# A change to a kernel

A Trainium2 kernel in Tile for eight cores. Each change is traced through the code before it is run; then its result is given, and at the end why.

## The inputs

From the reference program:

~~~python
D_MODEL = 1024
BATCH = 1
SEQ = 512
DEPTH = 2
HEAD_DIM = 64
MIX_WIDTH = D_MODEL
ATT_Q_HEADS = (MIX_WIDTH // 2) // HEAD_DIM
ATT_KV_HEADS = 2
ATT_GROUP = ATT_Q_HEADS // ATT_KV_HEADS
ATT_WIDTH = ATT_Q_HEADS * HEAD_DIM
ATT_KV_WIDTH = ATT_KV_HEADS * HEAD_DIM
WINDOW = 128
BLOCK = 128
RWKV_HEADS = (MIX_WIDTH // 4) // HEAD_DIM
RWKV_WIDTH = RWKV_HEADS * HEAD_DIM
DECAY_LORA = 64
ICLR_LORA = 64
GATE_LORA = 128
RWKV_GN_EPS = 64e-5
CONV_WIDTH = MIX_WIDTH - ATT_WIDTH - RWKV_WIDTH
CONV_K = 3
ATT_PROJ_WIDTH = ATT_WIDTH + 2 * ATT_KV_WIDTH
RWKV_SIZES = (RWKV_WIDTH, RWKV_WIDTH, RWKV_WIDTH, DECAY_LORA, ICLR_LORA, GATE_LORA)
RWKV_PROJ_WIDTH = 3 * RWKV_WIDTH + DECAY_LORA + ICLR_LORA + GATE_LORA
CONV_PROJ_WIDTH = 3 * CONV_WIDTH
PROJ_WIDTH = ATT_PROJ_WIDTH + RWKV_PROJ_WIDTH + CONV_PROJ_WIDTH
D_FF = 2816
N_MOD = 9
EPS = 1e-6
kernel_name = "hymba_style_hybrid_swa_rwkv7_shortconv_macaron_adaln"
_drawn_inputs = setup_float32
def setup_float32(seed: int = 0) -> dict:
    key = jax.random.key(0)
    ks = iter(jax.random.split(key, 32))
    nrm = lambda shape, s: jax.random.normal(next(ks), shape, jnp.float32) * s
    L, D = DEPTH, D_MODEL
    return {
        'x': nrm((BATCH, SEQ, D), 1.0),
        'c': nrm((BATCH, D), 1.0),
        'w_ada': nrm((L, D, N_MOD * D), 0.1 * D ** -0.5),
        'b_ada': nrm((L, N_MOD * D), 0.01),
        'g_ffn1': 1.0 + nrm((L, D), 0.05),
        'w_ffn1_in': nrm((L, D, 2 * D_FF), D ** -0.5),
        'w_ffn1_out': nrm((L, D_FF, D), D_FF ** -0.5),
        'g_mix': 1.0 + nrm((L, D), 0.05),
        'w_mix_in': nrm((L, D, PROJ_WIDTH), D ** -0.5),
        'w_mix_out': nrm((L, MIX_WIDTH, D), MIX_WIDTH ** -0.5),
        'att_q_gain': 1.0 + nrm((L, HEAD_DIM), 0.05),
        'att_k_gain': 1.0 + nrm((L, HEAD_DIM), 0.05),
        'att_sinks': nrm((L, ATT_Q_HEADS), 1.0),
        'rwkv_mu': jax.random.uniform(next(ks), (L, RWKV_PROJ_WIDTH), jnp.float32),
        'rwkv_w0': jax.random.uniform(next(ks), (L, RWKV_WIDTH), jnp.float32, -6.0, -1.0),
        'rwkv_w_w2': nrm((L, DECAY_LORA, RWKV_WIDTH), 0.1 * DECAY_LORA ** -0.5),
        'rwkv_a0': nrm((L, RWKV_WIDTH), 0.1),
        'rwkv_a_w2': nrm((L, ICLR_LORA, RWKV_WIDTH), 0.1 * ICLR_LORA ** -0.5),
        'rwkv_g_w2': nrm((L, GATE_LORA, RWKV_WIDTH), GATE_LORA ** -0.5),
        'rwkv_k_k': 1.0 + nrm((L, RWKV_WIDTH), 0.1),
        'rwkv_k_a': 1.0 + nrm((L, RWKV_WIDTH), 0.1),
        'rwkv_r_k': nrm((L, RWKV_HEADS, HEAD_DIM), 0.1),
        'rwkv_gn_w': 1.0 + nrm((L, RWKV_WIDTH), 0.05),
        'rwkv_gn_b': nrm((L, RWKV_WIDTH), 0.01),
        'conv_w': nrm((L, CONV_K, CONV_WIDTH), CONV_K ** -0.5),
        'g_ffn2': 1.0 + nrm((L, D), 0.05),
        'w_ffn2_in': nrm((L, D, 2 * D_FF), D ** -0.5),
        'w_ffn2_out': nrm((L, D_FF, D), D_FF ** -0.5),
    }
def setup_float32(seed=0):
    import zlib
    import numpy as np
    out = dict(_drawn_inputs(seed))
    spreads = {}
    factors = {'att_q_gain': 6.777,
     'att_k_gain': 7.327,
     'att_sinks': 12.419,
     'rwkv_w_w2': 8.0,
     'rwkv_a0': 3.526,
     'rwkv_a_w2': 3.645,
     'rwkv_gn_w': 3.338,
     'rwkv_gn_b': 8.0}
    for name, (base, spread) in spreads.items():
        noise = np.random.default_rng([zlib.crc32(name.encode()), seed]).standard_normal(out[name].shape)
        drawn = base * np.exp(spread * noise) if base else spread * noise
        out[name] = __import__('jax').numpy.asarray(drawn.astype(out[name].dtype))
    for name, factor in factors.items():
        out[name] = (out[name] * factor).astype(out[name].dtype)
    return out
def setup_inputs():
    return {k: jnp.asarray(v).astype(jnp.bfloat16) for k, v in setup_float32(0).items()}
~~~

## The kernel

This version passes the check below.

~~~python
from concourse import mybir
import concourse.bass as bass
from concourse.masks import make_identity
BF = mybir.dt.bfloat16
F32 = mybir.dt.float32
FH = mybir.dt.float16
I32 = mybir.dt.int32
ALU = mybir.AluOpType
AF = mybir.ActivationFunctionType
EPS = 1e-6
GN_EPS = 64e-5
NEG = -1e30
E05 = 0.6065306597126334
RSK, RS1, RS0 = 7.091169937227611, -3.334380736793054, 4.997306299611438
NP = 4
TOK = 512 // NP
OWN = TOK // 8
WB = 2
def input_shard_spec():
    return {}
def kernel(tc, ins, outs):
    nc = tc.nc
    V, S, T, Pl = nc.vector, nc.scalar, nc.tensor, nc.gpsimd
    r = nc.sync.partition_id()
    ra = nc.scalar.partition_id()
    head = r // 2
    kvh = r // 4
    oth = r + 1 - 2 * (r % 2)
    ds = bass.ds
    SYNC = mybir.DependencyInfo(mybir.DependencyClass.Sync, mybir.DependencyReason.DATA)
    hist = []
    small = []
    limit = [800000]
    def load(dst, src, nbytes, after=None):
        if not nbytes and after is None:
            nc.scalar.dma_start(dst, src)
            return
        i = nc.sync.dma_start(dst, src)
        for q in small[:2]:
            nc.sync.dma_start(*q)
        del small[:2]
        if after:
            tc.add_manual_dep(i.ins, after.ins.name, SYNC, reason="window")
        tot = 0
        for (j, b) in reversed(hist):
            tot += b
            if tot >= limit[0]:
                tc.add_manual_dep(i.ins, j.ins.name, SYNC, reason="pace")
                break
        hist.append((i, nbytes))
    import contextlib
    st = contextlib.ExitStack()
    with st, tc.block(name="body", schedule_with_timeline_sim=True):
        wp = st.enter_context(tc.sbuf_pool(name="wts", bufs=1))
        wp2 = st.enter_context(tc.sbuf_pool(name="wts2", bufs=2))
        cp = st.enter_context(tc.sbuf_pool(name="consts", bufs=1))
        wk = st.enter_context(tc.sbuf_pool(name="work", bufs=WB))
        ps2 = st.enter_context(tc.psum_pool(name="ps2", bufs=2))
        ps1 = st.enter_context(tc.psum_pool(name="ps1", bufs=1))
        def bank(tag, dt=F32, n=512):
            return (ps1 if tag in ("mm", "at") else ps2).tile([128, n], dt, name=tag)
        def wv(name, l):
            return ins[name][l].rearrange("(kt p) c -> p kt c", p=128)
        fin, fout, wmi, wmo = {}, {}, {}, {}
        def load_ffn_in(l, f, after=None):
            fin[l, f] = wp2.tile([128, 8, 704], BF, name="fin")
            wi = wv(f"w_ffn{f}_in", l)
            for k in range(2):
                for g in range(2):
                    load(fin[l, f][:, 4 * k:4 * k + 4, g * 352:(g + 1) * 352], wi[:, 4 * k:4 * k + 4, ds(r * 352 + g * 2816, 352)], 360448, after)
        def load_ffn_out(l, f, after=None):
            w = ins[f"w_ffn{f}_out"]
            fout[l, f] = wp2.tile([128, 3, 1024], BF, name="fout")
            for a in range(2):
                load(fout[l, f][:, a, :], w[l, ds(r * 352 + 128 * a, 128), :], 262144, after)
            Pl.memset(fout[l, f][0:32, 2, :], 0.0)
            load(fout[l, f][32:128, 2, :], w[l, ds(r * 352 + 256, 96), :], 196608, after)
        def load_mix(l, after=None):
            w = wmi[l] = wp.tile([128, 8, 736], BF, name=f"wmi{l}")
            s = wv("w_mix_in", l)
            def piece(dst, n, off):
                load(w[:, :, dst:dst + n], s[:, :, off if isinstance(off, slice) else ds(off, n)], 2048 * n * (2 if n < 256 else 1), after)
            piece(128, 64, head * 64 + 1024)
            piece(192, 64, head * 64 + 768)
            piece(256, 256, slice(1536, 1792))
            piece(512, 64, kvh * 64 + 640)
            piece(576, 32, r * 32 + 1280)
            piece(608, 32, oth * 32 + 1280)
            piece(0, 64, r * 64)
            piece(64, 64, kvh * 64 + 512)
            piece(640, 32, r * 32 + 1792)
            piece(672, 32, r * 32 + 2048)
            piece(704, 32, r * 32 + 2304)
            o = wmo[l] = wp.tile([128, 1024], BF, name=f"wmo{l}")
            load(o[0:64, :], ins["w_mix_out"][l, ds(r * 64, 64), :], 131072, after)
            load(o[64:96, :], ins["w_mix_out"][l, ds(r * 32 + 512, 32), :], 65536, after)
            load(o[96:128, :], ins["w_mix_out"][l, ds(r * 32 + 768, 32), :], 65536, after)
        vrow1 = cp.tile([128, 128], BF, name="vrow1")
        vrow2 = cp.tile([72, 128], BF, name="vrow2")
        vrow3 = cp.tile([32, 128], BF, name="vrow3")
        Pl.memset(vrow3[:], 0.0)
        kp = lambda ap: ap.rearrange("l (k p) -> (l k) p", p=128)
        warm = cp.tile([128, 1], F32, name="warm")
        V.memset(warm[:], 0.0)
        S.activation(warm[:], warm[:], AF.Tanh)
        crow = cp.tile([8, 128], BF, name="crow")
        nc.sync.dma_start(crow[:], kp(ins["c"][:, :]))
        wada = [wp.tile([128, 8, 1152], BF, name="wada")]
        for k in range(2):
            load(wada[0][:, 4 * k:4 * k + 4, 0:384], wv("w_ada", 0)[:, 4 * k:4 * k + 4, ds(r * 384, 384)], 393216)
        xo = wk.tile([128, 1024], BF, name="ho")
        for p in range(NP):
            load(xo[p * OWN:(p + 1) * OWN, :], ins["x"][0, ds(ra * OWN + p * TOK, OWN), :], 0)
        small.append((vrow1[0:8, :], kp(ins["c"][:, :])))
        small.append((vrow1[8:24, :], kp(ins["g_ffn1"][:, :])))
        small.append((vrow1[56:128, :], kp(ins["b_ada"][0:1, :])))
        small.append((vrow1[24:40, :], kp(ins["g_mix"][:, :])))
        small.append((vrow1[40:56, :], kp(ins["g_ffn2"][:, :])))
        mu = ins["rwkv_mu"]
        small.append((vrow3[0:2, 0:64], mu[:, ds(head * 64 + 256, 64)]))
        small.append((vrow3[0:2, 64:128], mu[:, ds(head * 64, 64)]))
        small.append((vrow3[2:4, :], mu[:, 768:896]))
        small.append((vrow3[4:6, :], mu[:, 896:1024]))
        small.append((vrow3[6:8, 64:96], mu[:, ds(r * 32 + 512, 32)]))
        small.append((vrow3[6:8, 96:128], mu[:, ds(oth * 32 + 512, 32)]))
        small.append((vrow3[8:10, 0:64], ins["rwkv_w0"][:, ds(head * 64, 64)]))
        small.append((vrow3[8:10, 64:128], ins["rwkv_a0"][:, ds(head * 64, 64)]))
        small.append((vrow3[10:12, 0:64], ins["rwkv_k_k"][:, ds(head * 64, 64)]))
        small.append((vrow3[12:14, 0:64], ins["rwkv_k_a"][:, ds(head * 64, 64)]))
        small.append((vrow3[14:16, 0:64], ins["rwkv_r_k"].rearrange("l h d -> l (h d)")[:, ds(head * 64, 64)]))
        small.append((vrow3[16:18, 0:32], ins["rwkv_gn_w"][:, ds(r * 32, 32)]))
        small.append((vrow3[18:20, 0:32], ins["rwkv_gn_b"][:, ds(r * 32, 32)]))
        small.append((vrow3[20:26, 0:32], ins["conv_w"].rearrange("l k c -> (l k) c")[:, ds(r * 32, 32)]))
        small.append((vrow3[26:28, 0:64], ins["att_q_gain"][:, :]))
        small.append((vrow3[28:30, 0:64], ins["att_k_gain"][:, :]))
        sinkb = cp.tile([128, 2], BF, name="sinkb")
        small.append((sinkb[:], ins["att_sinks"][:, ds(r, 1)].rearrange("l o -> o l").to_broadcast([128, 2])))
        w3 = cp.tile([128, 2, 128], BF, name="w3")
        V.memset(w3[:], 0.0)
        small.append((w3[0:64, :, 0:64], ins["rwkv_w_w2"].rearrange("l k c -> k l c")[:, :, ds(head * 64, 64)]))
        small.append((w3[64:128, :, 64:128], ins["rwkv_a_w2"].rearrange("l k c -> k l c")[:, :, ds(head * 64, 64)]))
        wg2 = cp.tile([128, 2, 32], BF, name="wg2")
        small.append((wg2[:], ins["rwkv_g_w2"].rearrange("l k c -> k l c")[:, :, ds(r * 32, 32)]))
        load_ffn_in(0, 1)
        load_ffn_out(0, 1)
        for k in range(4):
            load(wada[0][:, 2 * k:2 * k + 2, 384:1152], wv("w_ada", 0)[:, 2 * k:2 * k + 2, ds(r * 768 + 3072, 768)], 393216)
        load_mix(0)
        def load_later(after):
            load(vrow2[:], kp(ins["b_ada"][1:2, :]), 0, after)
            load_ffn_in(0, 2, after)
            load_ffn_out(0, 2, after)
            wada.append(wp.tile([128, 8, 1152], BF, name="wada"))
            for q in range(4):
                load(wada[1][:, 2 * q:2 * q + 2, :], wv("w_ada", 1)[:, 2 * q:2 * q + 2, ds(r * 1152, 1152)], 589824, after)
            load_ffn_in(1, 1, after)
            load_ffn_out(1, 1, after)
            load_mix(1, after)
        ident = cp.tile([128, 128], BF, name="ident")
        make_identity(nc, ident[:])
        identh = cp.tile([128, 128], FH, name="identh")
        V.tensor_copy(identh[:], ident[:])
        identf = cp.tile([128, 128], F32, name="identf")
        V.tensor_copy(identf[:], ident[:])
        nident = cp.tile([64, 64], BF, name="nident")
        V.tensor_scalar(nident[:], ident[0:64, 0:64], -1.0, None, op0=ALU.mult)
        onesD = cp.tile([128, 128], BF, name="onesD")
        V.memset(onesD[:], 1.0 / 1024.0)
        ones1 = cp.tile([128, 64], BF, name="ones1")
        V.memset(ones1[:], 1.0)
        onesf = cp.tile([128, 128], F32, name="onesf")
        V.memset(onesf[:], 1.0)
        blk2 = cp.tile([128, 2], BF, name="blk2")
        V.memset(blk2[:], 0.0)
        V.memset(blk2[0:64, 0:1], 1.0 / 64.0)
        V.memset(blk2[64:128, 1:2], 1.0 / 64.0)
        zcol = cp.tile([128, 4], F32, name="zcol")
        V.memset(zcol[:], 0.0)
        maskS = cp.tile([128, 256], BF, name="maskS")
        Pl.memset(maskS[:], 0.0)
        Pl.affine_select(out=maskS[:, 0:128], in_=maskS[:, 0:128], pattern=[[1, 128]], compare_op=ALU.is_gt,
                         fill=NEG, base=0, channel_multiplier=-1)
        Pl.affine_select(out=maskS[:, 128:256], in_=maskS[:, 128:256], pattern=[[-1, 128]], compare_op=ALU.is_ge,
                         fill=NEG, base=0, channel_multiplier=1)
        maskA = cp.tile([128, 256], F32, name="maskA")
        Pl.memset(maskA[:, 0:128], -1.0)
        Pl.memset(maskA[:, 128:256], 1.0)
        Pl.affine_select(out=maskA[:, 0:128], in_=maskA[:, 0:128], pattern=[[1, 128]], compare_op=ALU.is_gt,
                         fill=0.0, base=0, channel_multiplier=-1)
        Pl.affine_select(out=maskA[:, 128:256], in_=maskA[:, 128:256], pattern=[[1, 128]], compare_op=ALU.is_ge,
                         fill=0.0, base=0, channel_multiplier=-1)
        Pl.memset(maskA[0:64, 64:128], 0.0)
        Pl.memset(maskA[0:64, 192:256], 0.0)
        scm = cp.tile([64, 256], F32, name="scm")
        V.memset(scm[:], 1.0)
        for q in range(4):
            V.memset(scm[:, 64 * q:64 * q + 1], 0.0)
        bk2 = [cp.tile([128, 2, 2, 128], FH, name=f"bk2_{p}") for p in range(2)]
        for p in range(2):
            Pl.memset(bk2[p][:], 0.0)
        eps65 = cp.tile([64, 2, 4, 65], F32, name="eP65")
        V.memset(eps65[:], 1.0)
        mhalf = cp.tile([128, 1], F32, name="mhalf")
        V.memset(mhalf[:], -0.5)
        def rsqrt(x, shape, nm):
            sl = (slice(0, shape[0]),) + tuple(slice(0, s) for s in shape[1:])
            y = wk.tile([128] + shape[1:], F32, name=f"rsy_{nm}")[sl]
            t = wk.tile([128] + shape[1:], F32, name=f"rst_{nm}")[sl]
            if nm in ('g0', 'g1'):
                Pl.tensor_tensor(y, x, mhalf[sl[0]].to_broadcast(shape), op=ALU.pow)
                return y
            ti = wk.tile([128] + shape[1:], I32, name=f"rsi_{nm}")[sl]
            V.tensor_scalar(ti, x.bitcast(I32), 1, None, op0=ALU.arith_shift_right)
            V.tensor_scalar(y.bitcast(I32), ti, -1.0, 1597463007.0, op0=ALU.mult, op1=ALU.add)
            V.tensor_tensor(t, y, y, op=ALU.mult)
            V.tensor_tensor(t, t, x, op=ALU.mult)
            V.scalar_tensor_tensor(t, t, RS1, t, op0=ALU.add, op1=ALU.mult)
            V.scalar_tensor_tensor(y, t, RS0, y, op0=ALU.add, op1=ALU.mult)
            return y
        cT = cp.tile([128, 8], BF, name="cT")
        cth = cp.tile([128, 8], F32, name="cth")
        pcr = bank("at", BF, 1024)
        T.transpose(pcr[:, 0:8], crow[:], ident[0:8, 0:8])
        ccol = cp.tile([128, 8], F32, name="ccol")
        V.tensor_copy(ccol[:], pcr[:, 0:8])
        S.activation(cth[:], ccol[:], AF.Tanh, scale=0.5)
        V.scalar_tensor_tensor(cth[:], cth[:], 1.0, ccol[:], op0=ALU.add, op1=ALU.mult)
        V.tensor_scalar(cT[:], cth[:], 0.5, None, op0=ALU.mult)
        hres = [cp.tile([128, 8, OWN], F32, name=f"hres{p}") for p in range(NP)]
        px = bank("pj", BF, 1024)
        for kt in range(8):
            T.transpose(px[:, kt * 64:(kt + 1) * 64], xo[0:64, kt * 128:(kt + 1) * 128], ident[0:64, 0:64])
        xT = cp.tile([128, 8, 64], F32, name="xT")
        V.tensor_copy(xT[:].rearrange("p a b -> p (a b)"), px[:, 0:512])
        agb = [cp.tile([128, 8, 8, OWN], FH, name=f"agb{p}") for p in range(NP)]
        rsb = [cp.tile([128, 8, TOK], FH, name=f"rsb{p}") for p in range(NP)]
        snd = [cp.tile([128, 8, 8, OWN], FH, name=f"snd{p}") for p in range(NP)]
        hnb = [cp.tile([128, TOK], FH, name=f"hnb{p}") for p in range(NP)]
        mb = [cp.tile([128, 8, n], F32, name=f"mb{i}") for i, n in enumerate((3, 6, 9))]
        NS = 13 * NP + 3
        cc = st.enter_context(tc.collective(
            replica_groups=[list(range(8))],
            shared_outs=[t[:] for t in (*agb, *rsb, *mb)], sems=NS))
        sems = list(cc.sems)
        def gather(dst, src, pat="R p f -> S p R f"):
            s = sems.pop(0)
            n = cc.remote_dma_broadcast_einops(dst, src, remote_sem=s, repeat=pat)
            cc.wait_inc(s, n, acquire=[dst])
        def a2a(p):
            s = sems.pop(0)
            n = cc.remote_dma_broadcast_einops(rsb[p][:], snd[p][:].rearrange("p s a b -> p s (a b)"), remote_sem=s,
                                               rearrange="R p S f -> S p R f")
            cc.wait_inc(s, n, acquire=[rsb[p][:]])
        def ag(p):
            gather(agb[p][:].rearrange("p r a b -> p r (a b)"), hnb[p][:])
        def mod_part(l, c0, n, i):
            ps = bank("at")
            for j in range(n):
                for k in range(8):
                    T.matmul(ps[:, j:j + 1], wada[l][:, k, c0 + j * 128:c0 + (j + 1) * 128], cT[:, k:k + 1],
                             start=(k == 0), stop=(k == 7))
            ms = cp.tile([128, n], F32, name=f"ms{i}")
            V.tensor_copy(ms[:], ps[:, 0:n])
            gather(mb[i][:], ms[:])
        mods = {}
        def mod_cols(l, kind, m, sc, g):
            o = cp.tile([128, 8], F32, name=f"mod{l}_{m}")
            i, base = (2, 0) if l else ((0, 0) if m < 3 else (1, 24))
            src = mb[i][:].rearrange("p a b -> p (a b)")[:, m * 8 - base:m * 8 - base + 8]
            b = vT1[:, 56 + m * 8:64 + m * 8] if l == 0 else vT2[:, m * 8:m * 8 + 8]
            V.tensor_tensor(o[:], src, b, op=ALU.add)
            if kind == 1:
                V.scalar_tensor_tensor(o[:], o[:], 1.0, g, op0=ALU.add, op1=ALU.mult)
            if kind == 2:
                V.tensor_scalar(o[:], o[:], sc, sc, op0=ALU.mult, op1=ALU.add)
            mods[l, m] = o
        def mod_ready(l, ms):
            for m in ms:
                f = m // 3
                g = vT1[:, 8 + 16 * f + 8 * l:16 + 16 * f + 8 * l]
                mod_cols(l, m % 3, m, 1.0 if f == 1 else 0.25, g)
        def norm(p, l, f):
            G, Sh = mods[l, 3 * f + 1], mods[l, 3 * f]
            h = hres[p]
            sq = wk.tile([128, 8, OWN], BF, name="nsq")
            S.activation(sq[:], h[:], AF.Square)
            hg = wk.tile([128, 8, OWN], F32, name="nhg")
            V.tensor_tensor(hg[:], h[:], G[:].unsqueeze(2).to_broadcast([128, 8, OWN]), op=ALU.mult)
            ps = bank("mm")
            for kt in range(8):
                T.matmul(ps[:, 0:OWN], onesD[:], sq[:, kt, :], start=(kt == 0), stop=(kt == 7))
            x = wk.tile([128, OWN], F32, name="nx")
            V.tensor_scalar(x[:], ps[:, 0:OWN], EPS, RSK, op0=ALU.add, op1=ALU.mult)
            y = rsqrt(x[:], [128, OWN], "n")
            V.tensor_tensor(hg[:], hg[:], y.unsqueeze(1).to_broadcast([128, 8, OWN]), op=ALU.mult)
            V.tensor_tensor(hnb[p][:].rearrange("p (a b) -> p a b", b=OWN), hg[:],
                            Sh[:].unsqueeze(2).to_broadcast([128, 8, OWN]), op=ALU.add)
        def red(p, gate):
            ps = bank("mm")
            for R in range(8):
                T.matmul(ps[:, 0:TOK], ident[:], rsb[p][:, R, :], start=(R == 0), stop=(R == 7))
            t = wk.tile([128, 8, OWN], F32, name="redt")
            V.tensor_tensor(t[:], ps[:, 0:TOK].rearrange("p (a b) -> p a b", b=OWN),
                            gate[:].unsqueeze(2).to_broadcast([128, 8, OWN]), op=ALU.mult)
            V.tensor_tensor(hres[p][:], hres[p][:], t[:], op=ALU.add)
        def out_proj(p, mms, tag, split=False):
            for h in range(2):
                ps = bank(tag)
                for j in range(4):
                    kt = 4 * h + j
                    for i, (w, a) in enumerate(mms):
                        T.matmul(ps[:, j * TOK:(j + 1) * TOK], w[:, kt * 128:(kt + 1) * 128], a, start=(i == 0), stop=(i == len(mms) - 1))
                dst = snd[p][:, :, 4 * h:4 * h + 4, :].rearrange("p s k t -> p k s t")
                src = ps[:].rearrange("p (k s t) -> p k s t", s=8, t=OWN)
                if split and h:
                    V.tensor_copy(dst, src)
                else:
                    S.activation(dst, src, AF.Copy)
            a2a(p)
        def ffn(p, l, f, middle=None):
            wi, wo = fin[l, f], fout[l, f]
            tag = "rw1" if p % 2 and (f, p) != (2, 1) else "pj"
            pgu = [bank(tag), bank(tag)]
            for g in range(2):
                for m in range(3):
                    lo = g * 352 + (m * 128 if m < 2 else 224)
                    for kt in range(8):
                        last = T.matmul(pgu[g][:, m * TOK:(m + 1) * TOK].rearrange("p (s t) -> p s t", t=OWN),
                                        wi[:, kt, lo:lo + 128], agb[p][:, :, kt, :], start=(kt == 0), stop=(kt == 7))
            th = wk.tile([128, 3 * TOK], F32, name="fth")
            act = wk.tile([128, 3 * TOK], FH, name="fact")
            S.activation(th[:], pgu[0][:, 0:3 * TOK], AF.Tanh, scale=0.5)
            V.scalar_tensor_tensor(th[:], th[:], 1.0, pgu[0][:, 0:3 * TOK], op0=ALU.add, op1=ALU.mult)
            V.tensor_tensor(act[:], th[:], pgu[1][:, 0:3 * TOK], op=ALU.mult)
            if middle:
                middle(last)
            out_proj(p, [(wo[:, m, :], act[:, m * TOK:(m + 1) * TOK]) for m in range(3)], "rw0", split=(l == 1 and f == 2 and p == 3))
        carry, outs_mix, mixes, pins = {}, {}, {}, {}
        NOSYNC = mybir.DependencyInfo(mybir.DependencyClass.NoSync, mybir.DependencyReason.DATA)
        def mix(P, l, window=None):
            w = wmi[l]
            rw = f"rw{P}"
            c0 = 256 * P
            blk = lambda t, b: t[:, 128 * b:128 * b + 128]
            def proj(ps, p, lo, n):
                for kt in range(8):
                    o = T.matmul(ps[0:n].rearrange("p (s t) -> p s t", t=OWN), w[:, kt, lo:lo + n],
                                 agb[p][:, :, kt, :], start=(kt == 0), stop=(kt == 7))
                return o
            for b in range(2):
                pA = bank("pj")
                for i in (1, 0, 3, 2):
                    o = proj(pA[:, i * 128:(i + 1) * 128], 2 * P + b, (128, 256, 384, 512)[i], 128)
                S.activation(raw[:, :, 1 + c0 + 128 * b:129 + c0 + 128 * b], pA[:].rearrange("p (a t) -> p a t", t=128), AF.Copy)
            if window:
                window(o)
            m1 = bank("pj")
            m2 = bank("pj")
            for i, d in ((1, m1[:, 256:512]), (0, m1[:, 0:256]), (2, m2[:, 0:256])):
                T.matmul(d, dmu[:, l, i, 0, :], raw[:, i, 1 + c0:257 + c0], start=True, stop=False)
                T.matmul(d, dmu[:, l, i, 1, :], raw[:, i, c0:256 + c0], start=False, stop=True)
            for b in range(2):
                d, t0 = m2[:, 256 + 128 * b:384 + 128 * b], c0 + 128 * b
                T.matmul(d, raw[:, 3, 1 + t0:129 + t0], dmu[:, l, 3, 0, :], start=True, stop=False)
                T.matmul(d, raw[:, 3, t0:128 + t0], dmu[:, l, 3, 1, :], start=False, stop=True)
            P3 = wk.tile([128, 256], FH, name="P3")
            S.activation(P3[0:64, :], m1[0:64, 256:512], AF.Tanh)
            S.activation(P3[64:128, :], m1[64:128, 256:512], AF.Copy)
            kkc = vT3[0:64, 10 + l:11 + l]
            ps3 = bank(rw)
            T.matmul(ps3[:, 0:256], w3[:, l, :], P3[:], start=True, stop=True)
            th3 = wk.tile([128, 256], F32, name="th3")
            S.activation(th3[:], ps3[:, 0:256], AF.Tanh, scale=0.5, bias=hwa[:, l:l + 1])
            P2 = wk.tile([64, 2, 256], FH, name="P2")
            S.activation(P2[:, 0, :], m1[0:64, 0:256], AF.Copy)
            S.activation(P2[:, 1, :], m1[64:128, 0:256], AF.Copy)
            kr_, rr_ = P2[:, 0, :], P2[:, 1, :]
            sqk = wk.tile([64, 256], BF, name="sqk")
            S.activation(sqk[:], kr_, AF.Square, scale=kkc)
            for b in range(2):
                T.matmul(ps3[:, 256 + b:257 + b], blk(sqk, b), ones1[0:64, 0:1], start=True, stop=True)
            lw = wk.tile([64, 256], F32, name="lw")
            V.tensor_scalar(lw[:], th3[0:64, :], -0.5 * E05, -0.5 * E05, op0=ALU.mult, op1=ALU.add)
            cum = wk.tile([64, 256], F32, name="cum")
            V.tensor_tensor_scan(cum[:], scm[:], lw[:], 0.0, ALU.mult, ALU.add)
            ch = lambda t: t.rearrange("p (c t) -> p c t", t=64)
            eP = eps65[:, P]
            iP = wk.tile([64, 256], F32, name="iP")
            S.activation(iP[:], cum[:], AF.Exp, scale=-1.0)
            S.activation(eP[:, :, 1:65], ch(cum[:]), AF.Exp)
            ka = wk.tile([64, 2, 256], FH, name="ka")
            V.tensor_scalar(ka[:, 0, :], th3[64:128, :], hkk[:, l:l + 1], hkk[:, l:l + 1], op0=ALU.mult, op1=ALU.add)
            V.tensor_scalar(ka[:, 1, :], th3[64:128, :], hka[:, l:l + 1], oka[:, l:l + 1], op0=ALU.mult, op1=ALU.add)
            V.tensor_tensor(ka[:], ka[:], kr_.unsqueeze(1).to_broadcast([64, 2, 256]), op=ALU.mult)
            k2 = ka[:, 1, :]
            d2 = wk.tile([128, 2], F32, name="d2")
            V.tensor_scalar(d2[:], ps3[:, 256:258], 1e-24, None, op0=ALU.max)
            V.reciprocal(d2[:], d2[:])
            vtok = wk.tile([128, 2, 128], FH, name="vtok")
            S.activation(vtok[:].rearrange("p b c -> p (b c)"), m2[:, 256:512], AF.Copy)
            P4 = wk.tile([128, 256], FH, name="P4")
            S.activation(P4[:], m2[:, 0:256], AF.Tanh, scale=0.5)
            KR = wk.tile([64, 2, 256], BF, name="KR")
            BbKb = wk.tile([64, 2, 256], BF, name="BbKb")
            V.tensor_tensor(BbKb[:, 0, :], ka[:, 0, :], iP[:], op=ALU.mult)
            V.scalar_tensor_tensor(ch(KR[:, 0, :]), ch(kr_), kkc, eP[:, :, 0:64], op0=ALU.mult, op1=ALU.mult)
            V.tensor_tensor(BbKb[:, 1, :], ka[:, 1, :], iP[:], op=ALU.mult)
            psA = bank(rw)
            for a in range(2):
                for b in range(2):
                    T.matmul(psA[:, (2 * a + b) * 128:(2 * a + b + 1) * 128], blk(BbKb[:, a, :], b), blk(KR[:, 0, :], b),
                             start=True, stop=True)
            MS = wk.tile([128, 2, 2, 128], FH, name="MS")
            for b in range(2):
                V.scalar_tensor_tensor(MS[:, 0, b, :], psA[:, 128 * b:128 * b + 128], d2[:, b:b + 1], maskA[:, 0:128],
                                       op0=ALU.mult, op1=ALU.mult)
            V.tensor_tensor(MS[:, 1], psA[:, 256:512].rearrange("p (b c) -> p b c", c=128),
                            maskA[:, 0:128].unsqueeze(1).to_broadcast([128, 2, 128]), op=ALU.mult)
            V.tensor_tensor(ch(KR[:, 1, :]), ch(rr_), eP[:, :, 1:65], op=ALU.mult)
            rk = wk.tile([64, 256], FH, name="rk")
            Pl.tensor_tensor(rk[:], k2, rr_, op=ALU.mult)
            BK = wk.tile([64, 2, 4, 64], FH, name="BK")
            Pl.tensor_tensor(BK[:], BbKb[:].rearrange("p a (c t) -> p a c t", t=64),
                             eP[:, :, 64:65].unsqueeze(1).to_broadcast([64, 2, 4, 64]), op=ALU.mult)
            dP = wk.tile([64, 4, 64], F32, name="dP")
            pins[l, P] = Pl.tensor_tensor(dP[:], identf[0:64, 0:64].unsqueeze(1).to_broadcast([64, 4, 64]),
                             eP[:, :, 64:65].to_broadcast([64, 4, 64]), op=ALU.mult)
            pC = bank("pj")
            for b in range(2):
                proj(pC[:, 128 * b:128 * b + 128], 2 * P + b, 0, 128)
                o = proj(pC[:, 256 + 128 * b:384 + 128 * b], 2 * P + b, 640, 96)
            qk = wk.tile([128, 256], FH, name="qk")
            S.activation(qk[:], pC[:, 0:256], AF.Copy)
            csb = wk.tile([64, 256], FH, name="csb")
            S.activation(csb[:], pC[0:64, 256:512], AF.Copy)
            V.tensor_tensor(ubuf[:, 2 + c0:258 + c0], csb[32:64, :], pC[64:96, 256:512], op=ALU.mult)
            sqq = wk.tile([128, 256], BF, name="sqq")
            S.activation(sqq[:], qk[:], AF.Square)
            yall = wk.tile([128, 256], FH, name="yall")
            yield o
            kw = dict(skip_group_check=True)
            psm = bank("mm")
            T.matmul(psm[32:64, 256:512], dmu[:, l, 3, 0, 64:96], raw[:, 3, 1 + c0:257 + c0], start=True, stop=False, **kw)
            T.matmul(psm[32:64, 256:512], dmu[:, l, 3, 1, 64:96], raw[:, 3, c0:256 + c0], start=False, stop=True, **kw)
            for k in range(3):
                T.matmul(psm[0:32, 256:512], cwd[:, l, k, :], ubuf[:, c0 + k:c0 + k + 256], start=(k == 0), stop=(k == 2), **kw)
            T.matmul(psm[64:96, 0:256], wg2[:, l, :], P4[:], start=True, stop=True, **kw)
            T.matmul(psm[64:96, 256:512], rkm[:, l, :], rk[:], start=False, stop=True, **kw)
            gsb = wk.tile([32, 256], F32, name="gsb")
            S.activation(gsb[:], psm[64:96, 0:256], AF.Identity, scale=0.5, bias=hg2[:, l:l + 1])
            vf = wk.tile([32, 256], F32, name="vf")
            S.activation(vf[:], psm[32:64, 256:512], AF.Copy)
            bv = wk.tile([32, 256], F32, name="bv")
            V.tensor_tensor(bv[:], psm[64:96, 256:512], vf[:], op=ALU.mult)
            V.tensor_tensor(yall[96:128, :], psm[0:32, 256:512], csb[0:32, :], op=ALU.mult)
            yield o
            ptt = bank(rw, FH, 1024)
            for b in range(2):
                T.transpose(ptt[:, 128 * b:128 * b + 128], MS[:, 0, b, :], identh[:])
            N_ = wk.tile([128, 2, 128], FH, name="NN0")
            S.activation(N_[:].rearrange("p b c -> p (b c)"), ptt[:, 0:256], AF.Copy)
            X = bank(rw)
            for b in range(2):
                T.matmul(X[:, 128 * b:128 * b + 64], blk(KR[:, 0, :], b), nident[:], start=(b == 0), stop=True, skip_group_check=True)
                T.matmul(X[:, 128 * b + 64:128 * b + 128], MS[:, 1, b, :], vtok[:, b, 64:128], start=False, stop=True, skip_group_check=True)
            N0, N1 = [N_[:, b, :] for b in range(2)], [MS[:, 0, b, :] for b in range(2)]
            for j in range(6):
                if j < 5:
                    pN = bank(rw)
                    nn = wk.tile([128, 512], BF, name="NN")
                    for b in range(2):
                        T.matmul(pN[:, 256 + 128 * b:384 + 128 * b], N0[b], N1[b], start=True, stop=True)
                        if j < 4:
                            T.matmul(pN[:, 128 * b:128 * b + 128], N1[b], N0[b], start=True, stop=True)
                    lo_ = 0 if j < 4 else 256
                    S.activation(nn[:, lo_:512], pN[:, lo_:512], AF.Copy)
                xs = wk.tile([128, 256], BF, name="xs")
                V.tensor_copy(xs[:], X[:, 0:256])
                for b in range(2):
                    T.matmul(X[:, 128 * b:128 * b + 128], N1[b], blk(xs, b), start=False, stop=True, skip_group_check=True)
                N0, N1 = [blk(nn, b) for b in range(2)], [nn[:, 256 + 128 * b:384 + 128 * b] for b in range(2)]
            GH = wk.tile([128, 2, 128], FH, name="GH")
            for b in range(2):
                S.activation(GH[:, b, :], X[:, 128 * b:128 * b + 128], AF.Copy, scale=d2[:, b:b + 1])
            yield o
            pqk = bank("at")
            for b in range(2):
                T.matmul(pqk[:, 2 * b:2 * b + 2], blk(sqq, b), blk2[:], start=True, stop=True)
            stt = wk.tile([128, 4], F32, name="stt")
            V.tensor_scalar(stt[:], pqk[:, 0:4], EPS, RSK, op0=ALU.add, op1=ALU.mult)
            rs = rsqrt(stt[:], [128, 4], "s")
            rq8 = wk.tile([128, 4], F32, name="rq8")
            V.tensor_scalar(rq8[:], rs, 0.125, None, op0=ALU.mult)
            for b in range(2):
                dk = wk.tile([128, 128], FH, name="dk")
                V.tensor_scalar(dk[:], identh[:], rs[:, 2 * b + 1:2 * b + 2], None, op0=ALU.mult)
                T.matmul(pqk[64:128, 128 * b + 128:128 * b + 256], qkgB[:, l, :], dk[:], start=True, stop=True)
            kn = wk.tile([64, 256], FH, name="kn")
            V.tensor_tensor(kn[:], qk[64:128, :], pqk[64:128, 128:384], op=ALU.mult)
            psR = bank("at")
            for b in range(2):
                for a in range(2):
                    T.matmul(psR[:, (2 * a + b) * 128:(2 * a + b + 1) * 128], blk(BbKb[:, a, :], b), blk(KR[:, 1, :], b),
                             start=True, stop=True)
            MR = wk.tile([128, 2, 2, 128], FH, name="MR")
            V.tensor_tensor(MR[:].rearrange("p a b c -> p (a b) c"), psR[:].rearrange("p (a c) -> p a c", c=128),
                            maskA[:, 128:256].unsqueeze(1).to_broadcast([128, 4, 128]), op=ALU.mult)
            sc = bank("at")
            knp = [carry.get("kn"), kn[:, 0:128]]
            vtp = [carry.get("vtok"), vtok[:, 0, 0:64]]
            lo = [0 if P else 128, 0]
            for b in range(2):
                q, o_ = qk[0:64, 128 * b:128 * b + 128], 256 * b
                T.matmul(sc[:, o_ + lo[b]:o_ + 256], ident[:], maskS[:, lo[b]:256], start=True, stop=False)
                if lo[b] == 0:
                    T.matmul(sc[:, o_:o_ + 128], q, knp[b], start=False, stop=False)
                T.matmul(sc[:, o_ + 128:o_ + 256], q, kn[:, 128 * b:128 * b + 128], start=False, stop=True)
            nm = wk.tile([128, 2], F32, name="nm")
            if P:
                V.tensor_reduce(nm[:], sc[:].rearrange("p (b c) -> p b c", c=256), axis=mybir.AxisListType.X, op=ALU.max)
            else:
                for b in range(2):
                    V.tensor_reduce(nm[:, b:b + 1], sc[:, 256 * b + lo[b]:256 * b + 256], axis=mybir.AxisListType.X, op=ALU.max)
            V.tensor_tensor(nm[:], nm[:], rq8[:].rearrange("p (b j) -> p b j", j=2)[:, :, 0], op=ALU.mult)
            V.tensor_scalar(nm[:], nm[:], sinkf[:, l:l + 1], -1.0, op0=ALU.max, op1=ALU.mult)
            pr = wk.tile([128, 512], FH, name="pr")
            den = wk.tile([128, 2], F32, name="den")
            for b in range(2):
                sl = slice(256 * b + lo[b], 256 * b + 256)
                S.activation(pr[:, sl], sc[:, sl], AF.Exp, bias=nm[:, b:b + 1], scale=rq8[:, 2 * b:2 * b + 1], accum_out=den[:, b:b + 1])
            es = wk.tile([128, 2], F32, name="es")
            S.activation(es[:], nm[:], AF.Exp, bias=sinkf[:, l:l + 1])
            V.tensor_tensor(den[:], den[:], es[:], op=ALU.add)
            V.reciprocal(den[:], den[:])
            pTp = bank("at")
            for b in range(2):
                dn = wk.tile([128, 128], FH, name="dn")
                V.tensor_scalar(dn[:], identh[:], den[:, b:b + 1], None, op0=ALU.mult)
                for j in range(lo[b] // 128, 2):
                    c = 256 * b + 128 * j
                    T.matmul(pTp[:, c:c + 128], pr[:, c:c + 128], dn[:], start=True, stop=True)
            pT = wk.tile([128, 512], FH, name="pT")
            S.activation(pT[:, lo[0]:512], pTp[:, lo[0]:512], AF.Copy)
            psO = bank("at")
            kw = dict(skip_group_check=True)
            for b in range(2):
                o_ = psO[0:64, 128 * b:128 * b + 128]
                if lo[b] == 0:
                    T.matmul(o_, vtp[b], pT[:, 256 * b:256 * b + 128], start=True, stop=False)
                T.matmul(o_, vtok[:, b, 0:64], pT[:, 256 * b + 128:256 * b + 256], start=(lo[b] > 0), stop=True)
            S.activation(yall[0:64, :], psO[0:64, 0:256], AF.Copy)
            carry["kn"], carry["vtok"] = kn[:, 128:256], vtok[:, 1, 0:64]
            yield o
            pbk = bank(rw, FH, 1024)
            for b in range(2):
                for a in range(2):
                    T.transpose(pbk[:, 128 * b + 64 * a:128 * b + 64 * a + 64],
                                BK[:, a, 2 * b:2 * b + 2, :].rearrange("p c t -> p (c t)"), identh[0:64, 0:64])
            pbv = pbk[:, 0:256].rearrange("p (b k) -> p b k", k=128)
            S.activation(bk2[P][0:64, :, 0, :], pbv[0:64], AF.Copy)
            S.activation(bk2[P][64:128, :, 1, :], pbv[64:128], AF.Copy)
            yn = wk.tile([128, 2, 32], FH, name="yn")
            mv = wk.tile([128, 2, 2], F32, name="mv")
            xv = wk.tile([128, 2], F32, name="xv")
            Ys, ETs, Qps = [], [], []
            M = carry.get("M") if P else None
            for b in range(2):
                ps = bank(rw)
                Y, psE, psQ = ps[:, 0:64], ps[0:64, 64:192], ps[0:64, 192:320]
                psS = ps[0:64, 320:448]
                G_, H_ = GH[:, b, 0:64], GH[:, b, 64:128]
                vr, bk = vtok[:, b, 64:128], bk2[P][:, b]
                ncs = 1 if (P == 1 and b == 1) else 2
                T.matmul(Y, MR[:, 0, b, :], H_, start=True, stop=False, **kw)
                T.matmul(psE.rearrange("p (c k) -> p c k", k=64), G_, bk[:, :, 0:64], start=False, stop=True, **kw)
                T.matmul(psQ, G_, MR[:, 0, b, :], start=False, stop=True, **kw)
                for c in range(ncs):
                    o_ = psS[:, 64 * c:64 * c + 64]
                    T.matmul(o_, bk[:, c, 0:64], H_, start=False, stop=False, **kw)
                    T.matmul(o_, bk[:, c, 64:128], vr, start=False, stop=True, **kw)
                T.matmul(Y, MR[:, 1, b, :], vr, start=False, stop=True, **kw)
                ET = wk.tile([64, 2, 64], FH, name="ET")
                V.tensor_tensor(ET[:], psE.rearrange("p (c k) -> p c k", k=64), dP[:, 2 * b:2 * b + 2, :], op=ALU.add)
                Qp = wk.tile([64, 128], FH, name="Qp")
                V.tensor_tensor(Qp[:], psQ, blk(KR[:, 1, :], b), op=ALU.add)
                Ys.append((ps, psS, ncs))
                ETs.append(ET)
                Qps.append(Qp)
            for b in range(2):
                ps, psS, ncs = Ys[b]
                Ms = []
                for c in range(2):
                    Ms.append(M)
                    if c >= ncs:
                        break
                    o_ = psS[:, 64 * c:64 * c + 64]
                    if M is not None:
                        T.matmul(o_, ETs[b][:, c, :], M[:], start=False, stop=True, **kw)
                    M = wk.tile([64, 64], FH, name=f"M{2 * b + c}")
                    V.tensor_copy(M[:], o_)
                for c in range(2):
                    if Ms[c] is not None:
                        T.matmul(ps[64 * c:64 * c + 64, 0:64], Qps[b][:, 64 * c:64 * c + 64], Ms[c][:], start=False, stop=True, **kw)
                bst = wk.tile([128, 6], F32, name="bst")
                V.bn_stats(bst[:], ps[:, 0:64])
                V.bn_aggr(mv[:, b, :], bst[:])
            carry["M"] = M
            V.tensor_scalar(xv[:], mv[:, :, 1], GN_EPS, None, op0=ALU.add)
            rg = rsqrt(xv[:], [128, 2], f"g{P}")
            for b in range(2):
                V.tensor_scalar(yn[:, b, :], Ys[b][0][:, 0:32], mv[:, b, 0:1], rg[:, b:b + 1], op0=ALU.subtract, op1=ALU.mult)
            psT = bank(rw, FH, 1024)
            for b in range(2):
                T.transpose(psT[0:32, 128 * b:128 * b + 128], yn[:, b, :], identh[:])
            y1 = wk.tile([32, 256], F32, name="y1")
            V.scalar_tensor_tensor(y1[:], psT[0:32, 0:256], vT3[0:32, 16 + l:17 + l], bv[:], op0=ALU.mult, op1=ALU.add)
            V.scalar_tensor_tensor(yall[64:96, :], y1[:], vT3[0:32, 18 + l:19 + l], gsb[:], op0=ALU.add, op1=ALU.mult)
            for b in range(2):
                outs_mix[l, 2 * P + b] = (wmo[l][:], blk(yall, b))
            yield o
        mod_part(0, 0, 3, 0)
        sq0 = cp.tile([128, 8, 64], BF, name="sq0")
        S.activation(sq0[:].rearrange("p a b -> p (a b)"), px[:, 0:512], AF.Square)
        ps = bank("mm")
        for kt in range(8):
            T.matmul(ps[:, 0:64], onesD[:], sq0[:, kt, :], start=(kt == 0), stop=(kt == 7))
        x0 = cp.tile([128, 64], F32, name="x0")
        V.tensor_scalar(x0[:], ps[:, 0:64], EPS, RSK, op0=ALU.add, op1=ALU.mult)
        y0 = rsqrt(x0[:], [128, 64], "0")
        vT1 = cp.tile([128, 128], F32, name="vT1")
        pt = bank("at", BF, 1024)
        T.transpose(pt[:, 0:128], vrow1[:], ident[:])
        V.tensor_copy(vT1[:], pt[:, 0:128])
        mod_ready(0, (0, 1, 2))
        G0, S0 = mods[0, 1], mods[0, 0]
        hg0 = cp.tile([128, 8, 64], F32, name="hg0")
        V.tensor_tensor(hg0[:], xT[:], G0[:].unsqueeze(2).to_broadcast([128, 8, 64]), op=ALU.mult)
        for p in range(NP):
            sl = slice(p * OWN, (p + 1) * OWN)
            V.tensor_tensor(hg0[:, :, sl], hg0[:, :, sl], y0[:, sl].unsqueeze(1).to_broadcast([128, 8, OWN]), op=ALU.mult)
            V.tensor_tensor(hnb[p][:].rearrange("p (a b) -> p a b", b=OWN), hg0[:, :, sl],
                            S0[:].unsqueeze(2).to_broadcast([128, 8, OWN]), op=ALU.add)
            ag(p)
        for p in range(NP):
            Pl.tensor_copy(hres[p][:], xT[:, :, p * OWN:(p + 1) * OWN])
        vT3 = cp.tile([128, 32], F32, name="vT3")
        omu = cp.tile([128, 8], F32, name="omu")
        hwa = cp.tile([128, 2], F32, name="hwa")
        hka = cp.tile([64, 2], F32, name="hka")
        hkk = cp.tile([64, 2], F32, name="hkk")
        oka = cp.tile([64, 2], F32, name="oka")
        qkg = cp.tile([64, 2], F32, name="qkg")
        rkm = cp.tile([64, 2, 32], FH, name="rkm")
        sinkf = cp.tile([128, 2], F32, name="sinkf")
        def small_consts():
            pt3 = bank("at", BF, 1024)
            T.transpose(pt3[:, 0:32], vrow3[:], ident[0:32, 0:32])
            V.tensor_copy(vT3[:], pt3[:, 0:32])
            V.tensor_scalar(omu[:], vT3[:, 0:8], -1.0, 1.0, op0=ALU.mult, op1=ALU.add)
            V.tensor_scalar(hwa[:], vT3[:, 8:10], 0.5, None, op0=ALU.mult)
            V.tensor_scalar(hkk[:], vT3[0:64, 10:12], 0.5, None, op0=ALU.mult)
            V.tensor_scalar(hka[:], vT3[0:64, 12:14], 0.5, None, op0=ALU.mult)
            V.tensor_scalar(oka[:], vT3[0:64, 12:14], -0.5, 1.0, op0=ALU.mult, op1=ALU.add)
            V.tensor_tensor(qkg[:], vT3[0:64, 26:28], vT3[0:64, 28:30], op=ALU.mult)
            V.tensor_tensor(rkm[:], onesf[0:64, 0:64].rearrange("p (l c) -> p l c", c=32), vT3[0:64, 14:16].unsqueeze(2).to_broadcast([64, 2, 32]), op=ALU.mult)
            tc.keep_in_program_order(V.tensor_copy(sinkf[:], sinkb[:]))
        dmu = cp.tile([128, 2, 4, 2, 128], FH, name="dmu")
        cwd = cp.tile([32, 2, 3, 32], FH, name="cwd")
        qkgB = cp.tile([128, 2, 64], FH, name="qkgB")
        hg2 = cp.tile([32, 2], F32, name="hg2")
        raw = cp.tile([128, 4, 513], FH, name="raw")
        Pl.memset(raw[:, :, 0:1], 0.0)
        ubuf = cp.tile([32, 514], FH, name="ubuf")
        Pl.memset(ubuf[:, 0:2], 0.0)
        def mix_consts(l):
            for i in range(4):
                S.activation(dmu[:, l, i, 0, :], identh[:], AF.Copy, scale=omu[:, 2 * i + l:2 * i + l + 1])
                S.activation(dmu[:, l, i, 1, :], identh[:], AF.Copy, scale=vT3[:, 2 * i + l:2 * i + l + 1])
            for k in range(3):
                V.tensor_scalar(cwd[:, l, k, :], identh[0:32, 0:32], vT3[0:32, 20 + 3 * l + k:21 + 3 * l + k], None, op0=ALU.mult)
            dq = cp.tile([64, 64], F32, name=f"dq{l}")
            V.tensor_scalar(dq[:], identf[0:64, 0:64], qkg[:, l:l + 1], None, op0=ALU.mult)
            pk = bank("at")
            T.matmul(pk[:, 0:64], onesf[0:64, :], dq[:], start=True, stop=True)
            T.matmul(pk[0:32, 64:65], wg2[:, l, :], ones1[:, 0:1], start=True, stop=True)
            V.tensor_copy(qkgB[:, l, :], pk[:, 0:64])
            V.tensor_scalar(hg2[:, l:l + 1], pk[0:32, 64:65], 0.5, None, op0=ALU.mult)
        vT2 = cp.tile([128, 72], F32, name="vT2")
        stages = []
        for l in range(2):
            for f in range(3):
                stages.append((l, f))
        def reduce_next(i, p):
            l, f = stages[i]
            red(p, mods[l, 3 * f + 2])
            if i < 5:
                norm(p, *stages[i + 1])
                return
            V.tensor_copy(hnb[p][:].bitcast(BF), hres[p][:].rearrange("p a b -> p (a b)"))
        def gather_next(i, p):
            if i < 5:
                ag(p)
                return
            hb, ab = hnb[p][:].bitcast(BF), agb[p][:].bitcast(BF)
            gather(ab, hb.rearrange("p (k t) -> p k t", t=OWN), "R p k t -> S p k R t")
        def finish(p):
            ab = agb[p][:].bitcast(BF)
            po = bank(f"rw{p % 2}", BF, 1024)
            for kt in range(8):
                T.transpose(po[:, kt * 128:(kt + 1) * 128], ab[:, kt, :, :].rearrange("p r t -> p (r t)"), ident[:])
            ho = wk.tile([128, 1024], BF, name="ho")
            V.tensor_copy(ho[:, 0:512], po[:, 0:512])
            S.activation(ho[:, 512:1024], po[:, 512:1024], AF.Copy)
            nc.sync.dma_start(outs[0][0, p * TOK:(p + 1) * TOK, :], ho[:])
        def rest_of_mods(last):
            with tc.issue_after(last.ins):
                mod_part(0, 384, 6, 1)
                mod_ready(0, range(3, 9))
        def mix_setup(last):
            with tc.issue_after(last.ins):
                small_consts()
                mix_consts(0)
        def both(last):
            rest_of_mods(last)
            mix_setup(last)
        def mods1(last):
            with tc.issue_after(last.ins):
                pt2 = bank("at", BF, 1024)
                T.transpose(pt2[:, 0:72], vrow2[:], ident[0:72, 0:72])
                V.tensor_copy(vT2[:], pt2[:, 0:72])
                mod_part(1, 0, 9, 2)
                mod_ready(1, range(9))
        def window1(o):
            load_ffn_in(1, 2, o)
            load_ffn_out(1, 2, o)
        middle = {(0, 1): both, (2, 0): lambda o: mix_consts(1)}
        prog = "C00 C01 R00 C02 R01 C03 R02 R03 C10 D10 D10 D10 D10 O10 O11 M00 C12 D12 D12 D12 D12 R10 R11 O12 O13 R12 R13  C20 C21 R20 C22 R21 C23 R22 C30 R23 C31 R30 C32 R31 C33 R32 R33 C40 D40 D40 D40 D40 O40 O41 C42 D42 D42 D42 D42 R40 R41 O42 O43 R42 R43  C50 C51 R50 C52 R51 C53 R52 F50 F51 R53 F52 F53"
        for ev in prog.split():
            i, p = int(ev[1]), int(ev[2])
            l, f = stages[i]
            if ev[0] == "O":
                out_proj(p, [outs_mix[l, p]], f"rw{p // 2}")
                if p == 0 and (l, 1) in pins:
                    tc.add_manual_dep(cc.last_trigger.ins, pins[l, 1].ins.name, NOSYNC, reason="queue")
            elif ev[0] == "F":
                finish(p)
            elif ev[0] in "RN":
                with tc.high_priority() if f != 1 else contextlib.nullcontext():
                    reduce_next(i, p)
                if ev[0] == "R":
                    gather_next(i, p)
            elif ev[0] == "G":
                gather_next(i, p)
            elif ev[0] == "D":
                next(mixes[i, p])
            elif ev[0] == "M":
                mods1(o)
            elif f == 1:
                steps = mix(p // 2, l, None if p else (load_later, window1)[l])
                o = next(steps)
                mixes[i, p] = steps
            else:
                ffn(p, l, 1 if f == 0 else 2, middle.get((i, p)))
~~~

## The check

Each version is built for the chip and then run in the instruction-level simulator with its race detector on. The run must end, and the outputs must be finite and agree with the reference within bounds. A version can fail by a data race, a semaphore race, a deadlock, NaN or inf, wrong values, a read of memory that it has not written, or a refusal by the build. The simulator fills memory that was never written with NaN and refuses most reads of bytes that still belong to an earlier tile. Tile gives a tile its slot at its first write; tiles of one tag take their slots in the order in which the code first writes them, while other ready work may be reordered; a deadlock over slots is found when the kernel is built.

## Change 1, to the kernel above

~~~diff
--- before.py
+++ after.py
@@ -109,8 +109,7 @@
         for k in range(2):
             load(wada[0][:, 4 * k:4 * k + 4, 0:384], wv("w_ada", 0)[:, 4 * k:4 * k + 4, ds(r * 384, 384)], 393216)
         xo = wk.tile([128, 1024], BF, name="ho")
-        for p in range(NP):
-            load(xo[p * OWN:(p + 1) * OWN, :], ins["x"][0, ds(ra * OWN + p * TOK, OWN), :], 0)
+        load(xo[0:64, :].rearrange("(p t) d -> p t d", p=NP), ins["x"][0].rearrange("(p q) d -> p q d", p=NP)[:, ds(ra * OWN, OWN), :], 0)
         small.append((vrow1[0:8, :], kp(ins["c"][:, :])))
         small.append((vrow1[8:24, :], kp(ins["g_ffn1"][:, :])))
         small.append((vrow1[56:128, :], kp(ins["b_ada"][0:1, :])))
~~~

### Trace

1. There is one hunk, in the prologue. The loop of four `load(xo[p * OWN:(p + 1) * OWN, :], ..., 0)` calls becomes one `load`. It touches the tile `xo` (tag "ho" of `wk`, [128, 1024] bf16, 2048 bytes per partition), the DRAM input `x`, and the ACT DMA queue. No PSUM bank, collective semaphore or pool tag changes.

2. Path through `load`: `nbytes` is 0 and `after` is None, so `nc.scalar.dma_start(dst, src)` is issued and the function returns. Neither `hist` nor `small` is touched. The pacing sums therefore stay the same, and `small[:2]` is still drained by the same later loads. The offset uses `ra`, read on `nc.scalar`, which is the issuing engine.

3. Source: `ins["x"][0]` is [512, 1024]. The rearrangement with p=4 gives [4, 128, 1024], and the slice `ds(ra * OWN, OWN)` gives [4, 16, 1024]. Entry (p, t) is row 128p + 16·ra + t. The old source row was `ra * OWN + p * TOK` + t with TOK = 128, the same row. For ra = 7, p = 3, t = 15 it is 384 + 112 + 15 = 511, the last row, so the source stays in bounds.

4. Destination shape: `xo[0:64, :]` as "(p t) d -> p t d" with p=4 gives [4, 16, 1024]. The shapes agree and the logical row 16p + t equals the old one. Both sides are bf16, so no cast is asked of a hardware queue.

5. Does the destination pattern describe those partitions to the DMA hardware? With a row of 1024 elements the pattern is [16·1024, 4], [1024, 16], [1, 1024]. Dim 0 steps 16 partitions, and the second dim steps one whole partition. The Trainium skill's DMA page says that an SBUF-side DMA pattern whose non-leading dim steps whole partitions builds and runs, but that the partition comes from dim 0 only and later steps run inside that partition's row. Its example, a `(k p) f -> p k f` view, has the dims in another order, but the rule covers this pattern. The exemption is for a destination walked through a shape register; here the shape is constant and only the source offset is a register.

6. Hand trips under that rule. For p=0, t=0, partition 0 gets bytes 0–2047 of `xo`, which is right. For t=1 the write goes to partition 0 at byte offset 2048, past the tile's row. For t=15 it goes to offsets 30720–32767, still on partition 0. For p=3 the same happens on partition 48. So only partitions 0, 16, 32 and 48 of `xo` receive data; the other 60 of the 64 rows get none, and 30 KiB of other tiles on four partitions may be overwritten.

7. Could the two outer dims fold into [1024, 64], since 16·1024 = 16 × 1024? Arithmetically they fold, and a folded pattern would address 64 partitions correctly. No printed line folds them, and the source cannot fold the same way, because its p step is 128 rows. The Trainium skill does not say that such a fold occurs. This leaves a real chance of a correct run.

8. Who else writes those `xo` rows before the read? The reader is `T.transpose(px[:, kt * 64:(kt + 1) * 64], xo[0:64, ...], ident[0:64, 0:64])` for kt 0 to 7. No memset of `xo` exists, and the later "ho" tiles are written in `finish`, long after. Partition 1 is thus unwritten at kt = 0.

9. Ordering: the transposes need a wait on the one DMA in place of four. Tile derives it from the tile access, and the full increment of 16 stands for all data landed. On the declared tile bytes no wait is missing. The stray bytes of step 6 lie outside what the pattern names as `xo`, so nothing would order them against their owners; that is a secondary hazard.

10. Descriptors: 64 runs of 2048 bytes, and the outer dim of 4 limits the copy to 4 engines. That is slower, and far below 65,535 per engine.

11. Ranking: the first certain fault under the stated addressing rule is the transpose reading 60 unwritten `xo` partitions. Stray overwrites come next, and a builder refusal of the pattern is possible. A fold of the contiguous partition dims would make it pass. The expected result is failure by a read of unwritten memory.

Verdict before the run: it reads memory that it has not written, or goes out of bounds (chance of passing: 42 in 100).

### Result

The version read memory that it had not written, or went out of bounds.

~~~text
concourse.bass_interp.WorkerFailure: Worker process crashed during simulation: 1 (exit code 1), 4 (exit code 1), 5 (exit code 1), 7 (exit code 1), 8 (exit code 1)
Worker 1 raised ValueError: ho_129: access pattern [[16384, 4], [1, 16384]] at element offset 0, with 2-byte elements, spans bytes [0, 32768) of each partition, counted from the tensor's first byte there, but the tensor's bytes there are [0, 2048). On trn2 a run past the end does not wrap into the next partition: it lands on whatever is allocated after the tensor in the same one. Keep the access inside the tensor, or allocate one tensor that covers the whole range
(The other workers' errors are in this exception's `raised`, and on stderr.)
~~~

## Trying a fix

Steps 5 and 6 found it: `[[16384, 4], [1, 16384]]` is the folded (t, d) run, 32768 bytes per partition against the 2048 of `ho_129`. One DMA needs a destination whose partitions come from dim 0 alone.

~~~diff
--- before.py
+++ after.py
@@ -110,5 +110,6 @@
             load(wada[0][:, 4 * k:4 * k + 4, 0:384], wv("w_ada", 0)[:, 4 * k:4 * k + 4, ds(r * 384, 384)], 393216)
         xo = wk.tile([128, 1024], BF, name="ho")
-        load(xo[0:64, :].rearrange("(p t) d -> p t d", p=NP), ins["x"][0].rearrange("(p q) d -> p q d", p=NP)[:, ds(ra * OWN, OWN), :], 0)
+        xs0 = ins["x"][0].rearrange("(p q) (k c) -> p (q k) c", p=NP, c=128).rearrange("p j c -> j p c")
+        load(xo[:, 0:512].rearrange("j (p c) -> j p c", p=NP), xs0[ds(ra * 128, 128), :, :], 0)
         small.append((vrow1[0:8, :], kp(ins["c"][:, :])))
         small.append((vrow1[8:24, :], kp(ins["g_ffn1"][:, :])))
@@ -228,8 +229,9 @@
         hres = [cp.tile([128, 8, OWN], F32, name=f"hres{p}") for p in range(NP)]
         px = bank("pj", BF, 1024)
-        for kt in range(8):
-            T.transpose(px[:, kt * 64:(kt + 1) * 64], xo[0:64, kt * 128:(kt + 1) * 128], ident[0:64, 0:64])
+        for p in range(NP):
+            T.transpose(px[:, p * 128:(p + 1) * 128], xo[:, p * 128:(p + 1) * 128], ident[:])
+        pxv = px[:, 0:512].rearrange("p (b a) -> p a b", a=8)
         xT = cp.tile([128, 8, 64], F32, name="xT")
-        V.tensor_copy(xT[:].rearrange("p a b -> p (a b)"), px[:, 0:512])
+        V.tensor_copy(xT[:], pxv)
         agb = [cp.tile([128, 8, 8, OWN], FH, name=f"agb{p}") for p in range(NP)]
         rsb = [cp.tile([128, 8, TOK], FH, name=f"rsb{p}") for p in range(NP)]
@@ -620,5 +622,5 @@
         mod_part(0, 0, 3, 0)
         sq0 = cp.tile([128, 8, 64], BF, name="sq0")
-        S.activation(sq0[:].rearrange("p a b -> p (a b)"), px[:, 0:512], AF.Square)
+        S.activation(sq0[:], pxv, AF.Square)
         ps = bank("mm")
         for kt in range(8):
~~~

Partition 8t + kt takes 128 columns for each p, so dim 0 steps one partition and every run stays within 1024 bytes. Four transposes put token 16p + t, block kt at column 8(16p + t) + kt; `pxv` restores that order for both readers. The source starts at row index 128·ra, at most 896 of 1024. No tile grows. The risk is a refusal of the merged DRAM view or a slip in the column order; both look small. Chance of passing: 88 in 100.

The patched version passed the check.

The pass confirms one load for `xo`, its DRAM view and both readers of `pxv`; the patched version was not run on a chip. The patch cures the overrun and adds no order. It keeps the single ACT DMA but gives up the token-per-partition layout: in the order of the transfer its source comes in 512 runs of 256 bytes, while its destination has one run of 1024 bytes in each of the 128 partitions, and `pxv` reads PSUM with a step of 8. `xT` and `sq0`, the two readers of the new column order, were both mended.

## Why change 1 failed

The deciding rule stands on the Trainium skill's DMA page: the partition comes from dim 0 alone, and a run past the tensor's end lands in whatever is allocated after it in the same partition. Before the change each slice `xo[p * OWN:(p + 1) * OWN, :]` stepped one row in dim 0. The pattern is wrong for the chip too: the page reports such DMAs mis-addressing on trn2. This kernel was not run there.

The trace in hindsight. Step 5 decided it, with the byte offsets of step 6. The root rule was right, but the event ranked first was not.
Step 11: "the first certain fault under the stated addressing rule is the transpose reading 60 unwritten `xo` partitions". The message reports the access pattern's own overrun.
Step 9: "that is a secondary hazard". Those stray bytes are the reported fault.
Step 10: "64 runs of 2048 bytes". The destination in the message has 4 runs of 32768 bytes.
Step 7's doubt is settled: t and d merged, p and t did not. Step 11's possible builder refusal is settled too, since the error came during simulation.
The patched version has neither the overrun nor the unwritten rows: its load fills columns 0 to 511 of all 128 rows, which is all that its four transposes read.

To carry over. When several DMAs into row slices of an SBUF tile are merged into one through a rearrange that splits the partition axis, check that only dim 0 steps partitions, and compare the bytes that the later dims span together with the tile's row. A destination walked through a shape register may step partitions in later dims.
